# A change to a kernel

A Trainium2 kernel in raw Bass. Each change is traced through the code before it is run; then its result is given, and at the end why.

## The inputs

From the reference program:

~~~python
D_MODEL = 1024
BATCH = 1
SEQ = 256
DEPTH = 1
GRID_W = 64
CTX_LEN = 256
D_MIX = D_MODEL
D_POOL = D_MIX // 2
POOL_WINDOWS = (2, 4, 8, 16)
POOL_GW = D_POOL // len(POOL_WINDOWS)
D_ATTN = D_MIX - D_POOL
NA_HEADS = 8
NA_HEAD_DIM = D_ATTN // NA_HEADS
NA_KH_MAX = 8
NA_KW = 16
D_IN = D_POOL + 3 * D_ATTN
PEER_HEADS = 8
PEER_NKEYS = 128
PEER_N_EXPERTS = PEER_NKEYS * PEER_NKEYS
PEER_TOPK = 16
PEER_DKEY = 256
PEER_TOKEN_BLOCK = 128
N_MOD = 6
EPS = 1e-6
HG_HEADS = 8
HG_DK = 128
HG_DV = 128
HG_WIDTH = HG_HEADS * HG_DK
HG_VWIDTH = HG_HEADS * HG_DV
HG_CHUNK = 64
NSA_HEADS = 16
NSA_KV = 4
NSA_GROUP = NSA_HEADS // NSA_KV
NSA_DH = 64
NSA_WIDTH = NSA_HEADS * NSA_DH
NSA_KVW = NSA_KV * NSA_DH
CMP_LEN = 32
CMP_STRIDE = 16
CMP_HIDDEN = 256
SEL_BLOCK = 64
SEL_TOPK = 16
WINDOW = 512
Q_BLOCK = 64
ROPE_THETA = 500000.0
ROPE_DIM = NSA_DH // 4
D_FF = 4 * D_MODEL
PLE_DIM = 256
NEG = -1e30
N_IN = int(sum(IN_SIZES))
_drawn_inputs = setup_inputs
def setup_inputs(seed=0):
    out = dict(first_inputs(seed))
    for name, value in second_inputs(seed + 1).items():
        if name != "x":
            out[name + "_2"] = value
    return out
def setup_inputs(seed=0):
    import zlib
    import numpy as np
    out = dict(_drawn_inputs(seed))
    spreads = {}
    factors = {'ada_b': 3.403, 'norm1_g': 3.552, 'na_rpb': 8.0, 'cmp_pe_k_2': 8.0, 'norm2_g': 3.219}
    for name, (base, spread) in spreads.items():
        noise = np.random.default_rng([zlib.crc32(name.encode()), seed]).standard_normal(out[name].shape)
        drawn = base * np.exp(spread * noise) if base else spread * noise
        out[name] = jnp.asarray(drawn.astype(out[name].dtype))
    for name, factor in factors.items():
        out[name] = (out[name] * factor).astype(out[name].dtype)
    return out
~~~

## The kernel

This version passes the check below. Parts that the changes do not touch are left out, as marked.

~~~python
from contextlib import ExitStack
import math
import numpy as np
import concourse.bass as bass
from concourse import mybir
P = 128
T = 256
TT = T // P
D = 1024
C = D // P
RING = 4
UNIT = 2048
GRID = 64
KW = 16
NA_H = 8
DH = 64
HP = 16
# ... lines 18 to 24 stand in the diff
NSA_G = 4
EPS = 1e-6
NEG = -1e30
LEVELS = 7
F32 = mybir.dt.float32
U32 = mybir.dt.uint32
# ... lines 31 to 33 left out
AX = mybir.AxisListType
# ... lines 35 to 42 stand in the diff
    UNITS[_name] = _n
    _n += _count
N_UNITS = _n
# ... lines 46 to 67 left out
def constants():
    first = np.zeros((P, 2 * P + GRID), np.float32)
# ... lines 70 to 77 left out
        at, n = CONST2[name]
# ... lines 79 to 89 left out
    for base in (0, 64):
# ... lines 91 to 99 left out
        half = 1 << level
# ... lines 101 to 106 left out
    for g, w in enumerate((2, 4, 8, 16)):
        lo, hi = np.clip(t - w // 2, 0, T), np.clip(t + w // 2, 0, T)
        in_win = (t[:, None] >= lo[None, :]) & (t[:, None] < hi[None, :])
# ... lines 110 to 117 stand in the diff
        def sem(name):
            return stack.enter_context(nc.semaphore(name))
        ring = [sb(f"ring{s}", [P, UNIT]) for s in range(RING)]
        res = sb("res", [P, TT, D])
        act_t = sb("act_t", [P, C, T])
        cols = sb("cols", [P, N_COLS])
        c1 = sb("c1", [P, 2 * P + GRID])
        mod = sb("mod", [P, 6, C, 2])
        scale_t = sb("scale_t", [P, 3, C])
# ... lines 127 to 139 stand in the diff
                self.at = at
            def take(self, *shape):
                n = math.prod(shape)
                ap = arena[:, self.at:self.at + n]
                self.at += n
                assert self.at <= ARENA, self.at
                if len(shape) == 2:
                    return ap.rearrange("p (a b) -> p a b", a=shape[0])
                if len(shape) == 3:
                    return ap.rearrange("p (a b c) -> p a b c", a=shape[0], b=shape[1])
                return ap
        a1 = Area(0)
        hat = a1.take(TT, D)
        ctx_nat = a1.take(TT, D)
        ctx_t = a1.take(C, T)
# ... lines 155 to 170 left out
        a2 = Area(2048)
        pq_t = a2.take(HP, T)
        score = a2.take(TT, HP * NKEYS)
        rest = a2.take(HP * NKEYS)
        top = a2.take(TT, HP * TOPK)
        top_i = a2.take(TT, HP * TOPK)
# ... lines 177 to 204 stand in the diff
        vsw = a4.take(2, 512)
        gab = a4.take(8, 512)
# ... lines 207 to 218 left out
        hat3 = logf.rearrange("p h t -> p (h t)").rearrange("p (a b) -> p a b", a=TT)
# ... lines 220 to 242 left out
        a8 = Area(reuse)
# ... lines 244 to 250 stand in the diff
        emptied = [sem(f"bank_emptied{b}") for b in range(4)]
        sum_filled = [sem(f"sum_filled{b}") for b in range(4)]
        sum_emptied = [sem(f"sum_emptied{b}") for b in range(4)]
# ... lines 254 to 263 left out
        row_loaded = sem("row_loaded")
# ... lines 265 to 271 left out
        eps_ready = sem("eps_ready")
# ... lines 273 to 289 stand in the diff
        hg_pre = sem("hg_pre")
# ... lines 291 to 308 left out
        JOB = {}
        SUM = {}
        count = {"job": 0, "sum": 0}
        def jobs(name, n):
            JOB[name] = count["job"]
            count["job"] += n
# ... lines 315 to 321 stand in the diff
        NA_LAG_T, NA_LAG_V = 2, 3
# ... lines 323 to 335 left out
        WQ_KEY = []
        for k in range(8):
            WQ_KEY.append(("wq", k))
            if k in (2, 4, 6, 7):
                part = sum(step[0] == "key" for step in WQ_KEY) // TT
# ... lines 341 to 350 stand in the diff
            jobs(("level", n), 4)
        jobs(("level", 8), 2)
# ... lines 353 to 367 left out
        def bank(j):
            return psum[j % 4]
        def is_filled(eng, j):
            eng.wait_ge(filled[j % 4], j // 4 + 1)
        def is_emptied(eng, j):
            eng.wait_ge(emptied[j % 4], j // 4 + 1)
        def sum_bank(j):
            return psum[4 + j % 4]
        def sum_is_filled(eng, j):
            eng.wait_ge(sum_filled[j % 4], j // 4 + 1)
        def sum_is_emptied(eng, j):
            eng.wait_ge(sum_emptied[j % 4], j // 4 + 1)
# ... lines 380 to 391 left out
        AT_ITEMS = [(h // 2, t, h) for c in range(NSA_H // 2) for t in range(TT) for h in (2 * c, 2 * c + 1)]
        block = stack.enter_context(nc.Block())
        @block.sync
        def _(sp):
# ... lines 396 to 408 left out
            for s in range(N_UNITS % RING):
                sp.wait_ge(passed[s], N_UNITS // RING)
                sp.dma_start(ring[s][:], weights[N_UNITS // RING * RING + s]).then_inc(loaded[s], 16)
            for t in range(TT):
                sp.wait_ge(res_ready, 2 * 5 + t + 1)
                sp.dma_start(out[t * P:t * P + P, :], res[:, t, :]).then_inc(stored, 16)
# ... lines 415 to 421 stand in the diff
            pool.wait_ge(scale_ready, 1)
            pool.dma_start(poolw, pool_w).then_inc(poolw_loaded, 16)
            pool.dma_start(keys, keys_in).then_inc(keys_loaded, 16)
# ... lines 425 to 430 left out
# ... lines 431 to 438 stand in the diff
            pool.dma_start(pt, p_t).then_inc(const2_loaded, 16)
            for n in range(1, 4):
                pool.wait_ge(res_ready, 2 * (n + 2))
                pool.dma_start(row, rows_in[n:n + 1, :].broadcast_to([P, D])).then_inc(row_loaded, 16)
# ... lines 443 to 450 left out
        def _(pe):
            mm = nc.tensor.matmul
            def unit(u):
                pe.wait_ge(loaded[u % RING], 16 * (u // RING + 1))
                return ring[u % RING]
            def pass_previous(ins, u):
                if u:
                    ins.then_inc(passed[(u - 1) % RING], 1)
            def open_job(j):
                if j >= 4:
                    is_emptied(pe, j - 4)
                return bank(j)
            def open_sum(j):
                if j >= 4:
                    sum_is_emptied(pe, j - 4)
                return sum_bank(j)
# ... lines 467 to 484 left out
            def transposed_job(u, j, src, first=True):
                w = unit(u).rearrange("p (c n) -> p c n", c=C)
                b = open_job(j)
                for m in range(2):
                    for c in range(C):
                        last = mm(b[:, m * T:m * T + T], w[:, c, m * P:m * P + P], src[:, c, :],
                                  start=(c == 0), stop=(c == C - 1))
                        if first and m == 0 and c == 0:
                            pass_previous(last, u)
                last.then_inc(filled[j % 4], 1)
# ... lines 495 to 520 left out
            def transposes(name, src):
                for k in range(4):
# ... lines 523 to 528 left out
                    last.then_inc(filled[(JOB[name] + k) % 4], 1)
            def gate_rows(name, v):
                for k in range(2):
                    b = open_job(JOB[name] + k)
                    for m in range(4):
# ... lines 534 to 540 stand in the diff
# ... lines 541 to 549 left out
                def down(k, u, done, first, final):
# ... lines 551 to 553 left out
                    for r in range(2):
                        for t in range(TT):
                            for half in range(2):
# ... lines 557 to 562 left out
                                if final and r == 1:
                                    last.then_inc(sum_filled[s % 4], 1)
                    if not final:
                        last.then_inc(hid_used[k], 1)
# ... lines 567 to 586 stand in the diff
# ... lines 587 to 589 left out
                    if 0 <= k - NA_LAG_V < n:
                        values(k - NA_LAG_V)
# ... lines 592 to 598 stand in the diff
                    for z in range(2):
                        sum_weighted(2 * WEIGHED.index(u) + z, b, 4 * u + z, 2, None if z else before)\
                            .then_inc(weighted_used, 1)
# ... lines 602 to 608 stand in the diff
            pe.wait_ge(hat_ready, 2)
            transposes("ctx_t", ctx_nat)
# ... lines 611 to 614 left out
            for k in range(8):
# ... lines 616 to 620 left out
                elif k < 6:
                    transposed_job(u, j0 + 4 + 2 * (k - 4), act_t)
                    transposed_job(u, j0 + 5 + 2 * (k - 4), ctx_t, first=False)
                else:
# ... lines 625 to 631 stand in the diff
                    if k % 2 and z:
                        last.then_inc(sum_filled[SUM[f"ada{n}"] % 4], 1)
# ... lines 634 to 697 left out
            for step in WQ_KEY:
# ... lines 699 to 702 left out
                _, part, t = step
# ... lines 704 to 706 left out
                for m in range(4):
                    hp = 4 * part + m
# ... lines 709 to 758 stand in the diff
                is_emptied(pe, JOB["u_t"] + k)
# ... lines 760 to 763 left out
            hq, hk = hqf[:, 0:8, :], hqf[:, 8:16, :]
# ... lines 765 to 921 left out
# ... lines 922 to 928 stand in the diff
# ... lines 929 to 931 left out
        def _(act):
            fn = nc.scalar.activation
# ... lines 934 to 945 left out
            def evacuate(j, dst, scale=1.0, func=ACT.Copy):
                is_filled(act, j)
                fn(dst, bank(j)[:, :], func, scale=scale).then_inc(emptied[j % 4], 1)
# ... lines 949 to 957 left out
            def tokens_and_hidden(func, n, base):
                def raw(k, done):
                    act.wait_ge(hid_filled[k], done + 1)
                    act.wait_ge(hid_ready[k], done + 1)
                    fn(hidden[:, k, :], psum[k][:, :], func).then_inc(hid_raw[k], 1)
                with act.Fori(0, n // 2) as i:
                    raw(0, i + base)
                    raw(1, i + base)
# ... lines 966 to 1026 left out
            for step in WQ_KEY:
                if step[0] == "wq":
                    evacuate(JOB[step], flat2(pq_t[:, 2 * step[1]:2 * step[1] + 2, :]))
# ... lines 1030 to 1055 stand in the diff
            evacuate_scaled("u_t", act_t, lambda c: col("pre_mix", c), None)
            act.wait_ge(lb_ready, 1)
            fn(lbt[:, 1:3, :], lbt[:, 1:3, :], ACT.Exp).then_inc(lb_ready, 1)
# ... lines 1059 to 1147 left out
            def take_sums(name, dst, func=ACT.Copy):
                for k in range(4):
                    s = SUM[name] + k
                    sum_is_filled(act, s)
                    fn(dst[:, k // 2, (k % 2) * 512:(k % 2) * 512 + 512], sum_bank(s)[:, :], func)\
                        .then_inc(sum_emptied[s % 4], 1)
# ... lines 1154 to 1157 left out
            sum_squares(5, side, taken("w_out2"))
# ... lines 1159 to 1165 stand in the diff
            for k in (0, 2):
# ... lines 1167 to 1171 left out
        def _(dve):
            v = nc.vector
            chain = [0]
            def link(ins):
                chain[0] += 1
                ins.then_inc(dve_chain, 1)
                dve.wait_ge(dve_chain, chain[0])
# ... lines 1179 to 1186 stand in the diff
                dve.wait_ge(loaded[u % RING], 16 * (u // RING + 1))
# ... lines 1188 to 1219 left out
            def evacuate_scaled(name, dst, scale, shift):
                for k in (1, 3):
# ... lines 1222 to 1230 left out
                    last.then_inc(emptied[j % 4], 1)
# ... lines 1232 to 1239 stand in the diff
                        at = half * 512
                        v.tensor_tensor(scratch[:, t, at:at + 512], sum_bank(s)[:, :], rows[:, at:at + 512],
                                        ALU.mult).then_inc(sum_emptied[s % 4], 1)
                    for half in range(2):
                        sum_is_emptied(dve, SUM[name] + 2 * t + half)
                    v.tensor_tensor(res[:, t, :], res[:, t, :], scratch[:, t, :], ALU.add).then_inc(res_ready, 1)
            def products(n, base, used, factor):
                def one(k, pair, done):
                    dve.wait_ge(hid_raw[k], done + base + 1)
                    dve.wait_ge(hid_used[k], done + (used[k] + 1))
                    v.tensor_tensor(hidden[:, 2 + k, :], hidden[:, k, :], factor(k, pair), ALU.mult)\
                        .then_inc(hid_ready[k], 1)
                with dve.Fori(0, n // 2) as i:
                    one(0, 2 * i, i)
                    one(1, 2 * i + 1, i)
            dve.wait_ge(cols_loaded, 16)
            dve.wait_ge(silu_ready, 2)
            for k, u in enumerate(WEIGHED):
# ... lines 1258 to 1261 left out
                if k == 1:
                    dve.wait_ge(x_loaded, 16)
# ... lines 1264 to 1274 stand in the diff
            dve.wait_ge(scale_ready, 1)
# ... lines 1276 to 1312 left out
            def top16(values, left, n, width, best_of, index_of):
                one = lambda ap, k, w: ap[:, k * w:k * w + w]
# ... lines 1315 to 1324 left out
                link(last)
# ... lines 1326 to 1397 stand in the diff
            evacuate_scaled("u_t", act_t, lambda c: col("pre_mix", c), None)
# ... lines 1399 to 1401 left out
            v.tensor_tensor(lbt[:, 2, :], lg[:, 8:16], lbt[:, 0, :], ALU.subtract).then_inc(lb_ready, 1)
# ... lines 1403 to 1407 left out
            hq, hk = hqf[:, 0:8, :], hqf[:, 8:16, :]
# ... lines 1409 to 1586 left out
            def add_normed(n, src, r):
                for t in range(TT):
                    link(norm_gained(n, r, t, hat2, src))
                    add = v.tensor_tensor(res[:, t, :], res[:, t, :], hat2[:, t, :], ALU.add)
                    add.then_inc(res_ready, 1)
# ... lines 1592 to 1598 stand in the diff
# ... lines 1599 to 1601 left out
            for t in range(TT):
                v.tensor_tensor(merged[:, t, :], merged[:, t, :], side[:, t, :], ALU.mult).then_inc(merged_ready, 1)
            add_normed(8, merged, 3)
def column_units(w):
    return [w[:, n:n + 256].reshape(C, P, 256).transpose(1, 0, 2).reshape(P, UNIT) for n in range(0, w.shape[1], 256)]
def row_units_of(w):
    return [w[n:n + 256].reshape(2, P, D).transpose(1, 0, 2).reshape(P, UNIT) for n in range(0, w.shape[0], 256)]
def staggered(ups, downs):
    order = [ups[0], ups[1], downs[0]]
    for k in range(2, len(ups)):
        order += [ups[k], downs[k - 1]]
    return order + [downs[-1]]
def as_column(v):
    return v.reshape(-1, P).T
def kernel(**inputs):
# ... lines 1617 to 1621 left out
    first, second, band = constants()
    ada, w2 = a["ada_w"][0], a["w_in_2"][0]
# ... lines 1624 to 1633 stand in the diff
    ada_units = column_units(ada)
    stages = {
        "ada0": ada_units[0:4], "ada1": ada_units[4:8],
# ... lines 1637 to 1643 stand in the diff
        "ga": column_units(part("ga", 1024)), "gb": column_units(part("gb", 1024)),
# ... lines 1645 to 1650 left out
    weights = _np.empty((N_UNITS, P, UNIT), _np.float32)
    for name, first_unit in UNITS.items():
# ... lines 1653 to 1658 left out
    w2_in = _np.zeros((P, 2, 2, P), _np.float32)
# ... lines 1660 to 1665 left out
    data = {
        "weights": weights, "x": a["x"][0], "ctx_in": a["ctx"][0],
        "cols_in": _np.concatenate([as_column(small[n]) for n in COLS], 1),
# ... lines 1669 to 1674 stand in the diff
# ... lines 1675 to 1685 left out
~~~

## The check

Each version is built for the chip and then run in the instruction-level simulator with its race detector on. The run must end, and the outputs must be finite and agree with the reference within bounds. A version can fail by a data race, a semaphore race, a deadlock, NaN or inf, wrong values, a read of memory that it has not written, or a refusal by the build. The simulator fills memory that was never written with NaN and refuses most reads of bytes that still belong to an earlier tile.

## Change 1, to the kernel above

~~~diff
--- before.py
+++ after.py
@@ -18,7 +18,12 @@
 TOPK = 16
 PEER_H = 8
 NKEYS = 128
-EARLY = 14
+N_EXPERTS = NKEYS * NKEYS
+N_BUF = 11
+SLOTS = PEER_H * TOPK
+GROUP = 2
+RANK_STEPS = 24
+RANKED = RANK_STEPS - 1
 CMP = (T - 32) // 16 + 1
 HG_H = 8
 NSA_H = 16
@@ -35,8 +40,7 @@
 UNITS = {}
 _n = 0
 for _name, _count in (("ada0", 4), ("ada1", 4), ("w_in", 24), ("band", 1), ("w_out", 4),
-                      ("wq", 8), ("u_first", EARLY), ("v_first0", EARLY), ("v_first1", EARLY),
-                      ("peer", 2 * (NKEYS // 2 - EARLY)),
+                      ("wq", 8),
                       ("hq_hf", 8), ("hi_hg", 8), ("nsa_t", 8), ("vs_vw", 2), ("ga", 4), ("branch_a", 4),
                       ("wk1", 2), ("wv1", 2), ("gb", 4), ("branch_b", 4), ("w_out2", 4),
                       ("ple", 1), ("mlp", 32), ("ple_gate", 4)):
@@ -110,8 +114,8 @@
         band[g] = np.where(in_win, 1.0 / (hi - lo)[None, :], 0.0) - np.eye(T)
     band = band.reshape(4, TT, P, T).transpose(2, 1, 0, 3).reshape(P, UNIT)
     return first, second, np.ascontiguousarray(band.astype(np.float32))
-def build(nc, weights, x, ctx_in, cols_in, rows_in, gnorm_in, const1, const2, rpb, pool_w, keys_in, gate_w,
-          pe_t, w2_in, p_t, out):
+def build(nc, weights, x, ctx_in, cols_in, rows_in, gnorm_in, const1, const2, rpb, pool_w, keys_in, experts,
+          gate_w, pe_t, w2_in, p_t, out):
     with ExitStack() as stack:
         def sb(name, shape, dt=F32):
             return stack.enter_context(nc.sbuf_tensor(name, shape, dt))
@@ -127,13 +131,12 @@
         eps = sb("eps", [P, 2])
         silu_c = sb("silu_c", [P, C, 2])
         stat = sb("stat", [P, 9, 3, TT])
-        hk_t = sb("hk_t", [P, 3, T])
-        early_gates = sb("early_gates", [P, 4, 2, 2 * EARLY])
+        row = sb("row", [P, D])[:, :]
         hidden = sb("hidden", [P, 4, 512])
         ident = c1[:, 0:P]
         iota = c1[:, P:2 * P]
         win_mask = c1[:, 2 * P:]
-        ARENA = 32850
+        ARENA = 35600
         arena = sb("arena", [P, ARENA])
         class Area:
             def __init__(self, at):
@@ -177,28 +180,32 @@
         top_if = a2.take(TT, HP * TOPK)
         cand = a2.take(UNIT)
         cand_rest = a2.take(UNIT)
+        pick = cand_rest
         best = a2.take(TT, P)
         best_i = a2.take(P)
         part_a = a2.take(P)
         part_af = a2.take(P)
-        pick = a2.take(UNIT)
         chosen = a2.take(3, P)
-        soft = a2.take(4, PEER_H)
-        a2_end = a2.at
-        a3 = Area(0)
-        dense = a3.take(NKEYS, T)
-        LATE = NKEYS - 2 * EARLY
-        assert EARLY % 2 == 0 and EARLY < T // 16
-        early = dense[:, NKEYS - 2 * EARLY:, :]
-        keys = arena[:, NKEYS * T - HP * NKEYS:NKEYS * T]
-        assert a2_end <= (NKEYS - 2 * EARLY) * T
-        onehot = hidden.rearrange("p a b -> p (a b)")
-        junk = onehot.rearrange("p (t d) -> p t d", t=TT)
-        gate_row2 = act_t.rearrange("p c t -> p (c t)")[:, 0:D]
+        expert = a2.take(TT, P)
+        soft = a2.take(TT, P)
+        soft_sum = a2.take(2, PEER_H)
+        dots = a2.take(TT, P)
+        gelus = a2.take(TT, P)
+        factors = a2.take(TT, P)
+        gate_row2 = a2.take(D)
+        BUF_AT = a2.at
+        bufs = [arena[:, n * UNIT:n * UNIT + UNIT] for n in range(3)]
+        bufs += [arena[:, BUF_AT + n * UNIT:BUF_AT + n * UNIT + UNIT] for n in range((ARENA - BUF_AT) // UNIT)]
+        bufs.append(act_t.rearrange("p c t -> p (c t)"))
+        assert len(bufs) == N_BUF, len(bufs)
+        keys = bufs[-2]
+        assert BUF_AT + (N_BUF - 5) * UNIT >= a1.at
+        junk = hidden.rearrange("p a b -> p (a b)").rearrange("p (t d) -> p t d", t=TT)
+        gated = cand.rearrange("p (t d) -> p t d", t=TT)
+        diag = sb("diag", [P, 4, P])
         a4 = Area(0)
         c2 = a4.take(N_CONST2)
         gnorm = a4.take(P)
-        row = a4.take(D)
         hqf = a4.take(16, T)
         hig = a4.take(8, 512)
         nsa_t = a4.take(16, T)
@@ -244,7 +251,8 @@
         merged = a8.take(TT, D)
         side = a8.take(TT, D)
         hat2 = a8.take(TT, D)
-        psum = [stack.enter_context(nc.psum_tensor(f"bank{b}", [P, 512], F32)) for b in range(8)]
+        banks = stack.enter_context(nc.psum_tensor("bank", [P, 8 * 512], F32))
+        psum = [banks[:, b * 512:b * 512 + 512] for b in range(8)]
         loaded = [sem(f"unit_loaded{s}") for s in range(RING)]
         passed = [sem(f"unit_passed{s}") for s in range(RING)]
         filled = [sem(f"bank_filled{b}") for b in range(4)]
@@ -273,17 +281,20 @@
         hat_ready = sem("hat_ready")
         res_ready = sem("res_ready")
         dve_chain = sem("dve_chain")
-        onehot_ready = [sem(f"onehot_ready{h}") for h in range(4)]
-        early_ready = [sem(f"early_ready{h}") for h in range(4)]
-        tokens_filled = [sem(f"tokens_filled{h}") for h in range(4)]
-        tokens_placed = [sem(f"tokens_placed{h}") for h in range(4)]
+        gathered = [sem(f"gathered{n}") for n in range(N_BUF)]
+        freed = [sem(f"freed{n}") for n in range(N_BUF)]
+        expert_ready = sem("expert_ready")
+        dots_ready = sem("dots_ready")
+        gelu_ready = sem("gelu_ready")
+        factor_ready = sem("factor_ready")
+        diag_ready = sem("diag_ready")
         hid_filled = [sem(f"hid_filled{h}") for h in range(2)]
         hid_raw = [sem(f"hid_raw{h}") for h in range(2)]
         hid_ready = [sem(f"hid_ready{h}") for h in range(2)]
         hid_used = [sem(f"hid_used{h}") for h in range(2)]
         na_neg_ready = sem("na_neg_ready")
         na_norm = sem("na_norm")
-        chosen_ready = sem("chosen_ready")
+        soft_done = sem("soft_done")
         soft_ready = sem("soft_ready")
         soft_exp = sem("soft_exp")
         lb_ready = sem("lb_ready")
@@ -315,7 +326,7 @@
         def sums(name, n):
             SUM[name] = count["sum"]
             count["sum"] += n
-        jobs("ada01", 1), jobs("x_t", 4), jobs("ctx_t", 4), jobs("w_in", 12)
+        sums("ada01", 1), jobs("x_t", 4), jobs("ctx_t", 4), jobs("w_in", 12)
         for v in range(2, 6):
             sums(f"ada{v}", 1)
         jobs("pool", 2), jobs("pool_y", 2), jobs("gate1", 2)
@@ -341,10 +352,10 @@
                 WQ_KEY += [("key", part, t) for t in range(TT)]
         for step in WQ_KEY:
             jobs(step, 1)
-        for t in range(TT):
-            jobs(("u_first", t), EARLY // 2), jobs(("hk", t), 1)
+        jobs("gate2", 2), jobs("h2_nat", 4)
+        assert JOB["h2_nat"] % 4 == 0
         sums("peer", 4)
-        jobs("gate2", 2), jobs("u_t", 4)
+        jobs("u_t", 4)
         jobs("hq_hf", 8), jobs("hi_hg", 8)
         for n in range(8):
             jobs(("nsa_t", n), 1)
@@ -415,7 +426,7 @@
             sp.wait_ge(stored, 32)
         @block.gpsimd
         def _(pool):
-            for turn in (*tokens_filled, *tokens_placed, *hid_ready, *hid_used):
+            for turn in (*hid_ready, *hid_used):
                 pool.sem_inc(turn, 1)
             nc.gpsimd.memset(eps[:, 0:1], EPS).then_inc(eps_ready, 1)
             nc.gpsimd.memset(ones, 1.0).then_inc(ones_ready, 1)
@@ -431,8 +442,23 @@
             flat = bias.rearrange("p t h (i c) -> p (t h i) c", c=GRID)
             nc.gpsimd.tensor_tensor(flat, flat, win_mask.unsqueeze(1).broadcast_to([P, 64, GRID]), ALU.add)\
                 .then_inc(bias_masked, 1)
+            pool.dma_start(row, rows_in[0:1, :].broadcast_to([P, D])).then_inc(row_loaded, 16)
+            for part in range(4):
+                for t in range(TT):
+                    is_emptied(pool, JOB["key", part, t])
+            for k in range(4):
+                is_filled(pool, JOB["h2_nat"] + k)
+            for t in range(TT):
+                pool.wait_ge(expert_ready, t + 1)
+                for k in range(SLOTS):
+                    n = t * SLOTS + k
+                    if n >= N_BUF:
+                        pool.wait_ge(freed[n % N_BUF], n // N_BUF)
+                    pool.indirect_dma_start(
+                        bufs[n % N_BUF], None, experts,
+                        bass.IndirectOffsetOnAxis(expert[:, t, k:k + 1].bitcast(U32), 0),
+                        bounds_check=N_EXPERTS - 1, oob_is_err=False).then_inc(gathered[n % N_BUF], 16)
             pool.wait_ge(res_ready, 4)
-            pool.dma_start(row, rows_in[0:1, :].broadcast_to([P, D])).then_inc(row_loaded, 16)
             pool.dma_start(c2, const2).then_inc(const2_loaded, 16)
             pool.dma_start(gnorm, gnorm_in.broadcast_to([P, P])).then_inc(const2_loaded, 16)
             pool.dma_start(gw, gate_w).then_inc(const2_loaded, 16)
@@ -534,7 +560,7 @@
                         last = mm(b[:, m * P:m * P + P], mod[:, v, 4 * k + m, 0:1].broadcast_to([P, P]), ident,
                                   start=True, stop=True)
                     last.then_inc(filled[(JOB[name] + k) % 4], 1)
-            def mlp_like(first_unit, n, src, base, s0, begun=False, before_last=lambda: None):
+            def mlp(first_unit, n, src, s0):
                 def up(k, u, done):
                     slot, rnd = u
                     pe.wait_ge(loaded[slot], 16 * (rnd + 1))
@@ -567,20 +593,17 @@
                 def at(k, i=0):
                     u = first_unit + k
                     return u % RING, u // RING + i
-                if not begun:
-                    for k in range(4):
-                        open_sum(s0 + k)
-                up(0, at(0), base)
-                up(1, at(1), base)
-                down(0, at(2), base, not begun, False)
+                for k in range(4):
+                    open_sum(s0 + k)
+                up(0, at(0), 0)
+                up(1, at(1), 0)
+                down(0, at(2), 0, True, False)
                 with pe.Fori(0, n // 2 - 1) as i:
-                    up(0, at(3, i), i + (base + 1))
-                    down(1, at(4, i), i + base, False, False)
-                    up(1, at(5, i), i + (base + 1))
-                    down(0, at(6, i), i + (base + 1), False, False)
-                pe.wait_ge(hid_ready[1], base + n // 2 + 1)
-                before_last()
-                down(1, at(2 * n - 1), base + n // 2 - 1, False, True)
+                    up(0, at(3, i), i + 1)
+                    down(1, at(4, i), i, False, False)
+                    up(1, at(5, i), i + 1)
+                    down(0, at(6, i), i + 1, False, False)
+                down(1, at(2 * n - 1), n // 2 - 1, False, True)
             def attention(name, n, scores, transpose, values, between=lambda k: None):
                 for k in range(n + NA_LAG_V):
                     if k < n:
@@ -592,7 +615,7 @@
                     between(k)
             pe.wait_ge(silu_ready, 2)
             pe.wait_ge(ones_ready, 1)
-            b = open_job(JOB["ada01"])
+            b = open_sum(SUM["ada01"])
             before = None
             for u in ADA_ORDER:
                 if u in WEIGHED:
@@ -602,7 +625,7 @@
                 else:
                     last = adaln_unit(u, b, before)
                 before = u
-            last.then_inc(filled[JOB["ada01"] % 4], 1)
+            last.then_inc(sum_filled[SUM["ada01"] % 4], 1)
             pe.wait_ge(c1_loaded, 16)
             pe.wait_ge(hat_ready, 1)
             transposes("x_t", hat)
@@ -625,7 +648,7 @@
                     natural_job(u, j0 + 8 + 2 * (k - 6), act_t)
                     natural_job(u, j0 + 9 + 2 * (k - 6), ctx_t, first=False)
                 n = 2 + k // 2
-                b = sum_bank(SUM[f"ada{n}"])
+                b = open_sum(SUM[f"ada{n}"])
                 for z in range(2):
                     part = 2 * (k % 2) + z
                     last = sum_weighted(FIRST_WEIGHED + 2 * k + z, b, 2 * part, 1, ada_unit(n, part) - 1)
@@ -709,50 +732,30 @@
                     last = mm(b[:, m * P:m * P + P], pq_t[:, hp, t * P:t * P + P], keys[:, hp * P:hp * P + P],
                               start=True, stop=True)
                 last.then_inc(filled[j % 4], 1)
+            gate_rows("gate2", 5)
             for t in range(TT):
-                for k in range(EARLY // 2):
-                    transposed_job(UNITS["u_first"] + EARLY // 2 * t + k, JOB["u_first", t] + k, act_t)
-                b = open_job(JOB["hk", t])
-                pe.wait_ge(chosen_ready, t + 1)
-                for m in range(3):
-                    last = nc.tensor.transpose(b[:, m * P:m * P + P], chosen[:, m, :], ident)
-                last.then_inc(filled[JOB["hk", t] % 4], 1)
-            for k in range(4):
-                is_emptied(pe, JOB["hk", 1] - k)
-            def place(pair, i):
-                pe.wait_ge(onehot_ready[pair], i + 1)
-                pe.wait_ge(tokens_placed[pair], i + 1)
-                for n in (2 * pair, 2 * pair + 1):
-                    last = mm(psum[pair][:, n % 2 * P:n % 2 * P + P], onehot[:, n * P:n * P + P],
-                              onehot[:, D + n * P:D + n * P + P], start=True, stop=True)
-                last.then_inc(tokens_filled[pair], 1)
-            def early_down(k, t, r, half):
-                u = UNITS[f"v_first{t}"] + k
-                w = unit(u)
-                last = mm(sum_bank(SUM["peer"] + 2 * t + half)[:, :], early[:, 2 * k + r, t * P:t * P + P],
-                          w[:, r * D + half * 512:r * D + half * 512 + 512], start=(k == 0 and r == 0), stop=False)
-                if r == 0 and half == 0:
-                    pass_previous(last, u)
-            TURNS = T // 8
-            with pe.Fori(0, TURNS // 2) as i:
-                for pair in range(4):
-                    place(pair, i)
+                for half in range(2):
+                    b = open_job(JOB["h2_nat"] + 2 * t + half)
+                    for m in range(4):
+                        last = nc.tensor.transpose(b[:, m * P:m * P + P], act_t[:, 4 * half + m, t * P:t * P + P],
+                                                   ident)
+                    last.then_inc(filled[(JOB["h2_nat"] + 2 * t + half) % 4], 1)
             for k in range(4):
                 open_sum(SUM["peer"] + k)
-            for i in range(TURNS // 2, TURNS):
-                for pair in range(4):
-                    place(pair, i)
-                    k = i - TURNS // 2 - 1
-                    if 0 <= k < EARLY:
-                        early_down(k, 0, pair // 2, pair % 2)
-            for pair in range(4):
-                pe.wait_ge(early_ready[pair], 1)
-            for k in range(EARLY):
-                for r in range(2):
+            for t in range(TT):
+                for k in range(SLOTS):
+                    n = t * SLOTS + k
+                    pe.wait_ge(diag_ready, n + 1)
                     for half in range(2):
-                        early_down(k, 1, r, half)
-            mlp_like(UNITS["peer"], NKEYS // 2 - EARLY, act_t, 0, SUM["peer"], begun=True,
-                     before_last=lambda: gate_rows("gate2", 5))
+                        s = SUM["peer"] + 2 * t + half
+                        last = mm(sum_bank(s), diag[:, n % 4, :], bufs[n % N_BUF][:, D + half * 512:D + half * 512 + 512],
+                                  start=(k == 0), stop=(k == SLOTS - 1))
+                        if k == SLOTS - 1:
+                            last.then_inc(sum_filled[s % 4], 1)
+                    if k < SLOTS - 1:
+                        last.then_inc(freed[n % N_BUF], 1)
+                sum_is_filled(pe, SUM["peer"] + 2 * t + 1)
+                pe.sem_inc(freed[n % N_BUF], 1)
             pe.wait_ge(hat_ready, 4)
             transposes("u_t", hat3)
             for k in range(4):
@@ -922,7 +925,7 @@
             transposes("v_t", hat2)
             for k in range(4):
                 is_emptied(pe, JOB["v_t"] + k)
-            mlp_like(UNITS["mlp"], 16, act_t, (NKEYS // 2 - EARLY) // 2, SUM["mlp"])
+            mlp(UNITS["mlp"], 16, act_t, SUM["mlp"])
             pe.wait_ge(res_ready, 2 * 5)
             transposes("h_t", res)
             for k in range(4):
@@ -1030,26 +1033,31 @@
                 else:
                     _, part, t = step
                     evacuate(JOB[step], score[:, t, part * 512:part * 512 + 512])
-            for t in range(TT):
-                for k in range(EARLY // 2):
-                    n = EARLY // 2 * t + k
-                    evacuate(JOB["u_first", t] + k, flat2(early[:, 2 * n:2 * n + 2, :]), func=ACT.Gelu)
-                act.wait_ge(soft_ready, t + 1)
-                fn(chosen[:, 2, :], chosen[:, 2, :], ACT.Exp).then_inc(soft_exp, 1)
-                j = JOB["hk", t]
-                is_filled(act, j)
-                fn(hk_t[:, :, t * P:t * P + P], bank(j)[:, 0:3 * P].rearrange("p (a b) -> p a b", a=3), ACT.Copy)\
-                    .then_inc(emptied[j % 4], 1)
-            with act.Fori(0, T // 8) as i:
-                for pair in range(4):
-                    act.wait_ge(tokens_filled[pair], i + 2)
-                    g = psum[pair][:, 0:2 * P].rearrange("p (t j) -> p t j", t=2)
-                    fn(early_gates[:, pair], g[:, :, LATE:], ACT.Copy)
-                    fn(dense[:, 0:LATE, bass.ds(i * 8 + 2 * pair, 2)].rearrange("p j t -> p t j"),
-                       g[:, :, 0:LATE], ACT.Copy).then_inc(tokens_placed[pair], 1)
-            tokens_and_hidden(ACT.Gelu, NKEYS // 2 - EARLY, 0)
             for k in range(2):
                 evacuate(JOB["gate2"] + k, gate_row2[:, k * 512:k * 512 + 512])
+            def softmax_exp(t):
+                act.wait_ge(soft_ready, t + 1)
+                fn(soft[:, t, :], soft[:, t, :], ACT.Exp).then_inc(soft_exp, 1)
+            softmax_exp(0)
+            for t in range(TT):
+                act.wait_ge(soft_done, t + 1)
+                for g in range(SLOTS // GROUP):
+                    n = (t * SLOTS) // GROUP + g
+                    at = slice(g * GROUP, g * GROUP + GROUP)
+                    act.wait_ge(dots_ready, GROUP * (n + 1))
+                    fn(gelus[:, t, at], dots[:, t, at], ACT.Gelu).then_inc(gelu_ready, 1)
+                    act.wait_ge(gelu_ready, n + 1)
+                    for k in range(g * GROUP, g * GROUP + GROUP):
+                        fn(factors[:, t, k:k + 1], gelus[:, t, k:k + 1], ACT.Copy, scale=soft[:, t, k:k + 1])\
+                            .then_inc(factor_ready, 1)
+                    for k in range(g * GROUP, g * GROUP + GROUP):
+                        m = t * SLOTS + k
+                        act.wait_ge(factor_ready, m + 1)
+                        if m >= 4:
+                            act.wait_ge(freed[(m - 4) % N_BUF], (m - 4) // N_BUF + 1)
+                        fn(diag[:, m % 4, :], ident, ACT.Copy, scale=factors[:, t, k:k + 1]).then_inc(diag_ready, 1)
+                    if t == 0 and g == RANKED:
+                        softmax_exp(1)
             load_root()
             sum_squares(3, res, residual(2))
             sum_squares(4, res, residual(3))
@@ -1159,7 +1167,7 @@
             sum_squares(6, res, residual(4))
             evacuate_scaled("v_t", act_t, lambda c: col("pre_mlp", c), None)
             take_sums("ple", merged)
-            tokens_and_hidden(ACT.Relu, 16, (NKEYS // 2 - EARLY) // 2)
+            tokens_and_hidden(ACT.Relu, 16, 0)
             load_root()
             take_sums("mlp", side)
             sum_squares(7, side, taken("mlp"))
@@ -1179,8 +1187,7 @@
             def flat(ap):
                 return ap.rearrange("p a b -> p (a b)")
             def add_bias(n):
-                j = JOB["ada01"]
-                return v.tensor_tensor(mod[:, n], bank(j)[:, 16 * n:16 * n + 16].rearrange("p (c z) -> p c z", z=2),
+                return v.tensor_tensor(mod[:, n], sum_bank(SUM["ada01"])[:, 16 * n:16 * n + 16].rearrange("p (c z) -> p c z", z=2),
                                        cols[:, COLS["ada_b"][0] + 8 * n:COLS["ada_b"][0] + 8 * n + 8]
                                        .unsqueeze(2).broadcast_to([P, C, 2]), ALU.add)
             def weigh(n, u, z):
@@ -1232,8 +1239,8 @@
             def evacuate(j, dst):
                 is_filled(dve, j)
                 v.tensor_copy(dst, bank(j)[:, :]).then_inc(emptied[j % 4], 1)
-            def add_gated(name, rows, scratch):
-                for t in range(TT):
+            def add_gated(name, rows, scratch, tiles=range(TT)):
+                for t in tiles:
                     for half in range(2):
                         s = SUM[name] + 2 * t + half
                         sum_is_filled(dve, s)
@@ -1264,11 +1271,11 @@
                     norm(0, res, hat)
             dve.wait_ge(ctx_loaded, 16)
             norm(1, ctx_nat, ctx_nat)
-            j = JOB["ada01"]
-            is_filled(dve, j)
+            s = SUM["ada01"]
+            sum_is_filled(dve, s)
             add_bias(0)
-            add_bias(1).then_inc(emptied[j % 4], 1)
-            is_emptied(dve, j)
+            add_bias(1).then_inc(sum_emptied[s % 4], 1)
+            sum_is_emptied(dve, s)
             for z in range(2):
                 last = v.scalar_tensor_tensor(scale_t[:, z, :], mod[:, 1, :, z], 1.0, colset("norm1_g"), ALU.add, ALU.mult)
             last.then_inc(scale_ready, 1)
@@ -1326,72 +1333,101 @@
                 for k in range(n):
                     last = v.max_index(u32(half(index_of, k, 1)), half(best_of, k, 1), one(left, k, width))
                 link(last)
-            for _, part, t in (step for step in WQ_KEY if step[0] == "key"):
-                is_emptied(dve, JOB["key", part, t])
-                at = slice(4 * part * TOPK, 4 * part * TOPK + 4 * TOPK)
-                top16(score[:, t, part * 512:part * 512 + 512], rest[:, part * 512:part * 512 + 512], 4, NKEYS,
-                      top[:, t, at], top_i[:, t, at])
-            link(v.tensor_copy(flat(top_if), u32(flat(top_i))))
+            def best_eight(values, best_of, index_of, left, n, width, z, heads):
+                one = lambda ap, k: ap[:, k * width:k * width + width]
+                half = lambda ap, k: ap[:, k * TOPK + 8 * z:k * TOPK + 8 * z + 8]
+                for k in heads:
+                    last = v.max_index(u32(half(index_of, k)), half(best_of, k), one(values, k))
+                    if z == 0:
+                        last = v.match_replace(one(left, k), half(best_of, k), one(values, k), -3.0e38)
+                return last
+            def eight_max(values, best_of, width, z, heads):
+                for k in heads:
+                    last = v.max(best_of[:, k * TOPK + 8 * z:k * TOPK + 8 * z + 8], values[:, k * width:k * width + width])
+                return last
+            def rank(t, step):
+                wide = [P, PEER_H, TOPK, TOPK]
+                if step < 8:
+                    part, z = step // 2, step % 2
+                    at = slice(4 * part * TOPK, 4 * part * TOPK + 4 * TOPK)
+                    if z == 0:
+                        is_emptied(dve, JOB["key", part, t])
+                    first, left = score[:, t, part * 512:part * 512 + 512], rest[:, part * 512:part * 512 + 512]
+                    link(eight_max(left if z else first, top[:, t, at], NKEYS, z, range(4)))
+                    link(best_eight(left if z else first, top[:, t, at], top_i[:, t, at], left, 4, NKEYS, z, range(4)))
+                elif step == 8:
+                    link(v.tensor_copy(top_if[:, t, :], u32(top_i[:, t, :])))
+                    tv = top[:, t, :].rearrange("p (h z k) -> p h z k", z=2, k=TOPK)
+                    link(v.tensor_tensor(cand.rearrange("p (h a b) -> p h a b", h=PEER_H, a=TOPK),
+                                         tv[:, :, 0, :].unsqueeze(3).broadcast_to(wide),
+                                         tv[:, :, 1, :].unsqueeze(2).broadcast_to(wide), ALU.add))
+                elif step == 9:
+                    link(eight_max(cand, best[:, t, :], TOPK * TOPK, 0, range(PEER_H)))
+                elif step < 13:
+                    heads = (range(0, 3), range(3, 6), range(6, 8))[step - 10]
+                    link(best_eight(cand, best[:, t, :], best_i, cand_rest, PEER_H, TOPK * TOPK, 0, heads))
+                elif step == 13:
+                    link(eight_max(cand_rest, best[:, t, :], TOPK * TOPK, 1, range(PEER_H)))
+                elif step < 16:
+                    heads = (range(0, 4), range(4, 8))[step - 14]
+                    link(best_eight(cand_rest, best[:, t, :], best_i, cand_rest, PEER_H, TOPK * TOPK, 1, heads))
+                elif step < 22:
+                    z, turn = (step - 16) // 3, (step - 16) % 3
+                    op, by = (ALU.logical_shift_right, 4) if z == 0 else (ALU.bitwise_and, 15)
+                    pick3 = pick.rearrange("p (q a) -> p q a", a=TOPK)
+                    if turn == 0:
+                        link(v.tensor_scalar(u32(part_a), u32(best_i), by, None, op))
+                        link(v.tensor_copy(part_af, u32(part_a)))
+                        link(v.tensor_tensor(pick3, part_af.unsqueeze(2).broadcast_to([P, P, TOPK]),
+                                             iota[:, 0:TOPK].unsqueeze(1).broadcast_to([P, P, TOPK]), ALU.is_equal))
+                    elif turn == 1:
+                        ti = top_if[:, t, :].rearrange("p (h z k) -> p h z k", z=2, k=TOPK)
+                        pick4 = pick.rearrange("p (h k a) -> p h k a", h=PEER_H, k=TOPK)
+                        link(v.tensor_tensor(pick4, pick4, ti[:, :, z, :].unsqueeze(2).broadcast_to(wide), ALU.mult))
+                    else:
+                        link(v.tensor_reduce(chosen[:, z, :], pick3, AX.X, ALU.add))
+                elif step == 22:
+                    link(v.scalar_tensor_tensor(chosen[:, 2, :], chosen[:, 0, :], float(NKEYS), chosen[:, 1, :],
+                                                ALU.mult, ALU.add))
+                    v.tensor_copy(u32(expert[:, t, :]), chosen[:, 2, :]).then_inc(expert_ready, 1)
+                    v.tensor_tensor(weights8(t), best8(t), best8(t)[:, :, 0:1].broadcast_to([P, PEER_H, TOPK]),
+                                    ALU.subtract).then_inc(soft_ready, 1)
+                else:
+                    dve.wait_ge(soft_exp, t + 1)
+                    link(v.tensor_reduce(soft_sum[:, 0, :], weights8(t), AX.X, ALU.add))
+                    link(v.reciprocal(soft_sum[:, 1, :], soft_sum[:, 0, :]))
+                    v.tensor_tensor(weights8(t), weights8(t),
+                                    soft_sum[:, 1, :].unsqueeze(2).broadcast_to([P, PEER_H, TOPK]), ALU.mult)\
+                        .then_inc(soft_done, 1)
+            best8 = lambda t: best[:, t, :].rearrange("p (h k) -> p h k", h=PEER_H)
+            weights8 = lambda t: soft[:, t, :].rearrange("p (h k) -> p h k", h=PEER_H)
+            def dot(t, k):
+                n = t * SLOTS + k
+                dve.wait_ge(gathered[n % N_BUF], 16 * (n // N_BUF + 1))
+                b = (JOB["h2_nat"] + 2 * t) % 4
+                if n >= 2:
+                    dve.wait_ge(dots_ready, n - 1)
+                v.scalar_tensor_tensor(junk[:, n % 2, :], bufs[n % N_BUF][:, 0:D], 1.0,
+                                              banks[:, b * 512:b * 512 + D], ALU.mult, ALU.mult,
+                                              accum_out=dots[:, t, k:k + 1]).then_inc(dots_ready, 1)
+            for step in range(RANK_STEPS):
+                rank(0, step)
             for t in range(TT):
-                tv = top[:, t, :].rearrange("p (h z k) -> p h z k", z=2, k=TOPK)
-                wide = [P, PEER_H, TOPK, TOPK]
-                link(v.tensor_tensor(cand.rearrange("p (h a b) -> p h a b", h=PEER_H, a=TOPK),
-                                     tv[:, :, 0, :].unsqueeze(3).broadcast_to(wide),
-                                     tv[:, :, 1, :].unsqueeze(2).broadcast_to(wide), ALU.add))
-                top16(cand, cand_rest, PEER_H, TOPK * TOPK, best[:, t, :], best_i)
-                if t:
-                    is_filled(dve, JOB["hk", 0])
-                for z in range(2):
-                    op, by = (ALU.logical_shift_right, 4) if z == 0 else (ALU.bitwise_and, 15)
-                    link(v.tensor_scalar(u32(part_a), u32(best_i), by, None, op))
-                    link(v.tensor_copy(part_af, u32(part_a)))
-                    pick3 = pick.rearrange("p (q a) -> p q a", a=TOPK)
-                    link(v.tensor_tensor(pick3, part_af.unsqueeze(2).broadcast_to([P, P, TOPK]),
-                                         iota[:, 0:TOPK].unsqueeze(1).broadcast_to([P, P, TOPK]), ALU.is_equal))
-                    ti = top_if[:, t, :].rearrange("p (h z k) -> p h z k", z=2, k=TOPK)
-                    pick4 = pick.rearrange("p (h k a) -> p h k a", h=PEER_H, k=TOPK)
-                    link(v.tensor_tensor(pick4, pick4, ti[:, :, z, :].unsqueeze(2).broadcast_to(wide), ALU.mult))
-                    link(v.tensor_reduce(chosen[:, z, :], pick3, AX.X, ALU.add))
-                bt = best[:, t, :].rearrange("p (h k) -> p h k", h=PEER_H)
-                ct = chosen[:, 2, :].rearrange("p (h k) -> p h k", h=PEER_H)
-                rows8 = [P, PEER_H, TOPK]
-                v.tensor_tensor(ct, bt, bt[:, :, 0:1].broadcast_to(rows8), ALU.subtract).then_inc(soft_ready, 1)
-                dve.wait_ge(soft_exp, t + 1)
-                link(v.tensor_reduce(soft[:, 0, :], ct, AX.X, ALU.add))
-                link(v.reciprocal(soft[:, 1, :], soft[:, 0, :]))
-                v.tensor_tensor(ct, ct, soft[:, 1, :].unsqueeze(2).broadcast_to(rows8), ALU.mult)\
-                    .then_inc(chosen_ready, 1)
-            for t in range(TT):
-                is_emptied(dve, JOB["hk", t])
-            def onehots(token, pair):
-                at = 2 * pair * P
-                v.tensor_tensor(onehot[:, at:at + 2 * P].rearrange("p (t n) -> p t n", t=2),
-                                iota.unsqueeze(1).broadcast_to([P, 2, P]),
-                                hk_t[:, 0, bass.ds(token + 2 * pair, 2)].unsqueeze(2).broadcast_to([P, 2, P]),
-                                ALU.is_equal)
-                for n in (2 * pair, 2 * pair + 1):
-                    one = bass.ds(token + n, 1)
-                    last = v.tensor_scalar(onehot[:, D + n * P:D + n * P + P], iota, hk_t[:, 1, one],
-                                           hk_t[:, 2, one], ALU.is_equal, ALU.mult)
-                last.then_inc(onehot_ready[pair], 1)
-            def times_early(token, pair):
-                at = early[:, :, bass.ds(token + 2 * pair, 2)].rearrange("p j t -> p t j")
-                return v.tensor_tensor(at, early_gates[:, pair], at, ALU.mult)
-            for pair in range(4):
-                onehots(0, pair)
-            with dve.Fori(1, T // 8) as i:
-                for pair in range(4):
-                    dve.wait_ge(tokens_filled[pair], i + 1)
-                    dve.wait_ge(tokens_placed[pair], i + 1)
-                    times_early(i * 8 - 8, pair)
-                    onehots(i * 8, pair)
-            for pair in range(4):
-                dve.wait_ge(tokens_placed[pair], T // 8 + 1)
-                times_early(T - 8, pair).then_inc(early_ready[pair], 1)
-            products(NKEYS // 2 - EARLY, 0, (0, 0), lambda k, pair: dense[:, bass.ds(pair * 2, 2), :])
-            for k in range(2):
-                is_emptied(dve, JOB["gate2"] + k)
-            add_gated("peer", gate_row2, hat3)
+                for half in range(2):
+                    is_filled(dve, JOB["h2_nat"] + 2 * t + half)
+                for g in range(SLOTS // GROUP):
+                    for k in range(g * GROUP, g * GROUP + GROUP):
+                        dot(t, k)
+                    if t == 0 and g < RANKED:
+                        rank(1, g)
+                    if t == 0 and g == RANKED + 1:
+                        rank(1, RANKED)
+                    if t == 1 and g == 8:
+                        add_gated("peer", gate_row2, gated, range(1))
+                dve.wait_ge(dots_ready, (t + 1) * SLOTS)
+                for half in range(2):
+                    dve.sem_inc(emptied[(JOB["h2_nat"] + 2 * t + half) % 4], 1)
+            add_gated("peer", gate_row2, gated, range(1, TT))
             for t in range(TT):
                 norm_gained(3, 0, t, res, res).then_inc(res_ready, 1)
             norm(4, res, hat3)
@@ -1592,7 +1628,7 @@
             add_normed(5, side, 1)
             norm(6, res, hat2)
             evacuate_scaled("v_t", act_t, lambda c: col("pre_mlp", c), None)
-            products(16, (NKEYS // 2 - EARLY) // 2, ((NKEYS // 2 - EARLY) // 2, (NKEYS // 2 - EARLY) // 2 - 1), lambda k, pair: hidden[:, k, :])
+            products(16, 0, (0, 0), lambda k, pair: hidden[:, k, :])
             add_normed(7, side, 2)
             for k in (1, 3):
                 evacuate(JOB["h_t"] + k, flat(act_t[:, 2 * k:2 * k + 2, :]))
@@ -1624,10 +1660,6 @@
     at = {"hq": 0, "hf": 1024, "hi": 2048, "hg": 3072, "nq": 4096, "kc": 5120, "vc": 5376, "ks": 5632,
           "vs": 5888, "kw": 6144, "vw": 6400, "gate": 6656, "ga": 6704, "gb": 7728}
     part = lambda name, n: w2[:, at[name]:at[name] + n]
-    experts_u = a["peer_u"][0].reshape(P, NKEYS // 2, 2, D).transpose(1, 3, 2, 0)
-    experts_v = a["peer_v"][0].reshape(P, NKEYS // 2, 2 * D).transpose(1, 0, 2)
-    us = [column_units(u.reshape(D, 256))[0] for u in experts_u]
-    late = NKEYS // 2 - EARLY
     def compress_units(w):
         w = w.reshape(2, 16, DH, 256).transpose(0, 2, 1, 3).reshape(P, 16 * 256)
         return [w[:, :UNIT], w[:, UNIT:]]
@@ -1637,7 +1669,6 @@
         "w_in": [u for k, w in enumerate(column_units(a["w_in"][0])) for u in (w, *ada_units[8 + 2 * k:10 + 2 * k])],
         "band": [band], "w_out": row_units_of(a["w_out"][0]),
         "wq": column_units(a["peer_wq"][0]),
-        "u_first": us[late:], "v_first0": list(experts_v[late:]), "v_first1": list(experts_v[late:]), "peer": staggered(us[:late], list(experts_v[:late])),
         "hq_hf": column_units(part("hq", 2048)), "hi_hg": column_units(part("hi", 2048)),
         "nsa_t": column_units(part("nq", 1024)) + [column_units(part(n, 256))[0] for n in ("kc", "vc", "ks", "kw")],
         "vs_vw": [column_units(part(n, 256))[0] for n in ("vs", "vw")],
@@ -1669,6 +1700,7 @@
         "rows_in": _np.stack([a["final_g"], a["norm_post_mix_2"][0], a["norm_post_mlp_2"][0], a["norm_ple_2"].reshape(-1)]),
         "gnorm_in": a["hg_gnorm_2"], "const1": first, "const2": second, "rpb": shifted,
         "pool_w": a["pool_w"][0].transpose(1, 0, 2), "keys_in": a["peer_keys"][0].reshape(HP, NKEYS, P).transpose(2, 0, 1).reshape(P, HP * NKEYS),
+        "experts": _np.concatenate([a["peer_u"][0], a["peer_v"][0]], 1),
         "gate_w": part("gate", 48).reshape(C, P, 48).transpose(1, 0, 2),
         "pe_t": pe, "w2_in": w2_in.reshape(P, 4 * P),
         "p_t": a["p_2"][0, 0].T.reshape(2, P, T).transpose(1, 0, 2),
~~~

### Trace

1. Hunks in diff order.
- Constants: `EARLY` goes; `N_BUF = 11`, `GROUP = 2`, `RANK_STEPS = 24` come; the early, late and peer ring units go.
- `build` gains `experts`.
- SBUF: `row` and `diag` get their own tensors, `hk_t` and `early_gates` go, `ARENA = 35600`. Area a2 is redrawn with eleven `bufs`; `keys` and `gate_row2` move.
- PSUM: one tensor, sliced into eight banks.
- Semaphores: `gathered`, `freed`, `expert_ready`, `dots_ready`, `gelu_ready`, `factor_ready`, `diag_ready`, `soft_done`.
- `ada01` becomes a sum; `h2_nat` is a new job set.
- Pool: early row load, 256 gathers.
- PE: transposes and diagonal matmuls; `mlp` loses `base` and `begun`.
- ACT: gelu, factors, diagonals.
- DVE: `rank`, `dot`, split `add_gated`.
- Host: `experts` array.

2. Space in a2. From 2048: `pq_t` to 6144, `score` 10240, `rest` 12288, three tops 13824, `cand` 15872, `cand_rest` 17920, `best` 18176, three 128-wide tiles 18560, `chosen` 18944, `expert` 19200, `soft` 19456, `soft_sum` 19472, `dots`, `gelus` and `factors` 20240, `gate_row2` 21264. (35600-21264)/2048 = 7 exactly, so 3+7+1 = 11 buffers; the assert holds. `keys = bufs[-2]` is 33552 to 35600, and an assert keeps it above a1.

3. Total SBUF per partition: arena 142400, ring 32768, `res`, `act_t` and `hidden` 8192 each, `row` 4096, `diag` 2048, `c1` 1280, `mod` 384, `stat` 216, small tiles 616. That makes 208384, plus `cols`. The Trainium skill's SBUF page gives about 208 KiB usable. The roughly 4,400 left hold `cols` up to about 1100 columns; it holds per-128 columns of bias and gain vectors, on the order of a hundred. It fits.

4. Does a gather overwrite something live? Buffers 0 to 2 cover arena 0 to 6144: `hat` and `pq_t`. Pool waits `is_emptied(pool, JOB["key", part, t])` for all eight, so the PE reads of `pq_t` and `keys` are over. Buffer 10 is `act_t`; Pool waits for all four `h2_nat` jobs filled, after the last PE read, with the `wq` jobs earlier on the same engine. The a1 regions fed stages that precede `wq`. Closed.

5. Slot reuse. Gather n=11 waits `freed[0] >= 1`; n=127 uses slot 6; n=138 waits `freed[6] >= 12`, since 127 is the twelfth use (127//11 = 11). That increment comes from `pe.sem_inc` after `sum_is_filled(pe, SUM["peer"] + 2 * t + 1)`, and thus after the last matmul completes. The skill's PSUM page warns that a sequencer increment alone is no completion signal; here the wait stands before it. For other k the second half's matmul carries the increment. The DVE read of the first half precedes through dots, gelu, factor and diag.

6. `gathered[n % N_BUF]` waits 16*(n//11+1). Only one gather per slot is in flight because of `freed`, so no partial counts mix. The DMA page's warning about a shared semaphore does not apply.

7. ACT chain. `fn(gelus...)` waits `dots_ready >= 2(n+1)`, then `gelu_ready`, then `factor_ready >= m+1`. Slot m%4 of `diag` waits `freed[(m-4)%11] >= (m-4)//11+1`: m=4 waits `freed[0] >= 1`, m=131 waits the hand-made increment of 127. No overwrite of a diagonal in use.

8. Can the second softmax deadlock? DVE issues `rank(1,22)` at g=22, raising `soft_ready` to 2. ACT runs `softmax_exp(1)` after group 23, which needs 48 dots. DVE waits `soft_exp >= 2` only after g=24, with 50 dots issued. Gather 49 needs `freed` of 38, reached through ACT group 19. No cycle.

9. PSUM reads. `JOB["h2_nat"] % 4 == 0` is asserted, though the count before it is partly left out. Token tile 0 reads banks 0 and 1, tile 1 banks 2 and 3, as one 1024-column read. The advanced page says trn2 can read several banks with one instruction. In `dot` only one input is PSUM. PE meanwhile writes banks 4 to 7. `emptied` is raised once per bank after `dots_ready >= 128(t+1)`, so `u_t` opens correctly.

10. The removed `is_emptied(dve, JOB["gate2"] + k)`: does DVE read `gate_row2` too early? `gate2` is the two jobs before `h2_nat`, and `h2_nat+2` and `+3` open only when those are emptied. DVE waits `is_filled` on both before t=1, and `add_gated` comes at g=8. That supplies the order.

11. Ranking. For z=0, `max`, link, then index and replace into `left`, link; z=1 works on `left`. `pick = cand_rest` is first written at step 16, after the linked step 15. `gated = cand` is written at t=1, g=8, after step 12 of tile 1. `expert` is below 16384, exact in fp32. Row order i*128+j matches the old reshape of `peer_u`. `junk` slot n%2 waits for dot n-2.

12. `ada01` as sum 0 takes bank 4; `ada5` is sum 4 and `open_sum` waits for `sum_emptied[0] >= 1`, given by `add_bias(1)`. DVE raises it before it needs `ada5`.

13. Ring: units now total 132, 33 rounds, remainder 0; the last `wq` unit is passed by the first `hq_hf` job. In `mlp`, base 0 agrees with `hid_ready` and `hid_used` starting at 1 and `products(16, 0, (0, 0), ...)`; the removed wait repeated the hand-over that `raw` and `products` keep, though the inner lines of `down` are left out.

14. `row`: loaded early into its own tensor; the next load waits `res_ready >= 6`, after `norm_gained(3)` has read it for both tiles. `c2` waits for 4, after both residual additions and hence after all gathers were consumed.

15. Matmul math: `diag.T @ v` scales each token's row by its factor; start at k=0, each half in its own bank. ACT's Copy takes a `[P,1]` scale; the skill states scale may be a pointer operand.

16. Forecast: no fault was found. The riskiest access is the gather into a slot whose last reader was k=127, closed by `sum_is_filled` before `pe.sem_inc`. The remaining risk lies in omitted lines that may name `ada01` or depend on job parity.

Verdict before the run: it passes the check (chance of passing: 79 in 100).

### Result

The version passed the check. It also gave the right result on a Trainium2 chip.

## Why change 1 passed

A near version failed with a data race:

~~~text
RaceCondition: Single-core race (core 0)
WRITE(hidden) without proper synchronization with prior op WRITE(hidden) which is DVE instruction #599, but this WRITE is only synchronized with DVE instructions through #596.
Prior Instruction I-8042 : DVE TensorScalarPtr wait:S[gathered2]>=80 out=[dt.float32@hidden_set:[[2048, 128], [1, 1024]], dt.float32@arena_set+19518:[[35600, 128], [1, 1]]] in=[dt.float32@arena_set+4096:[[35600, 128], [1, 1024]], 1, dt.float32@bank_set:[[4096, 128], [1, 1024]]] op0=AluOpType.mult reverse0=False op1=AluOpType.mult reverse1=False apply_transpose=False is_tensor_scalar_addr=False is_scalar_tensor_tensor=True is_tensor_tensor_scan=False negate_second_output=False 
[cut]
~~~

From that version to this one (the hunks that bear on the fault; one other is left out):

~~~diff
--- before.py
+++ after.py
@@ -755,4 +755,6 @@
                     if k < SLOTS - 1:
                         last.then_inc(freed[n % N_BUF], 1)
+                sum_is_filled(pe, SUM["peer"] + 2 * t + 1)
+                pe.sem_inc(freed[n % N_BUF], 1)
             pe.wait_ge(hat_ready, 4)
             transposes("u_t", hat3)
@@ -1043,5 +1045,5 @@
                     n = (t * SLOTS) // GROUP + g
                     at = slice(g * GROUP, g * GROUP + GROUP)
-                    act.wait_ge(dots_ready, n + 1)
+                    act.wait_ge(dots_ready, GROUP * (n + 1))
                     fn(gelus[:, t, at], dots[:, t, at], ACT.Gelu).then_inc(gelu_ready, 1)
                     act.wait_ge(gelu_ready, n + 1)
@@ -1408,7 +1406,9 @@
                 dve.wait_ge(gathered[n % N_BUF], 16 * (n // N_BUF + 1))
                 b = (JOB["h2_nat"] + 2 * t) % 4
-                return v.scalar_tensor_tensor(junk[:, n % 2, :], bufs[n % N_BUF][:, 0:D], 1.0,
+                if n >= 2:
+                    dve.wait_ge(dots_ready, n - 1)
+                v.scalar_tensor_tensor(junk[:, n % 2, :], bufs[n % N_BUF][:, 0:D], 1.0,
                                               banks[:, b * 512:b * 512 + D], ALU.mult, ALU.mult,
-                                              accum_out=dots[:, t, k:k + 1])
+                                              accum_out=dots[:, t, k:k + 1]).then_inc(dots_ready, 1)
             for step in range(RANK_STEPS):
                 rank(0, step)
@@ -1418,6 +1418,5 @@
                 for g in range(SLOTS // GROUP):
                     for k in range(g * GROUP, g * GROUP + GROUP):
-                        last = dot(t, k)
-                    last.then_inc(dots_ready, 1)
+                        dot(t, k)
                     if t == 0 and g < RANKED:
                         rank(1, g)
@@ -1426,5 +1425,5 @@
                     if t == 1 and g == 8:
                         add_gated("peer", gate_row2, gated, range(1))
-                dve.wait_ge(dots_ready, (t + 1) * SLOTS // GROUP)
+                dve.wait_ge(dots_ready, (t + 1) * SLOTS)
                 for half in range(2):
                     dve.sem_inc(emptied[(JOB["h2_nat"] + 2 * t + half) % 4], 1)
~~~

The tightest reuse is `junk`, two slots inside `hidden`. Dot n and dot n-2 write the same `junk[:, n % 2, :]` on DVE. Here `dve.wait_ge(dots_ready, n - 1)` requires dots 0 to n-2 complete, since every dot now carries `.then_inc(dots_ready, 1)`.

The near version had no such wait. Its message names a write to `hidden` by a DVE instruction that waits `S[gathered2]>=80` and whose accumulator goes to arena 19518. With `dots` starting at 19472 that is n=46: slot 2, fifth use, 16*5=80. The cut message does not name the second writer; it is likely dot 48.

Through g=22 a `rank(1, g)` with its `link` waits fell between groups and ordered earlier dots. Group 23 runs none, as `g < RANKED` fails and the other call comes at g=24. So 46 and 48 stood with only the `gathered` waits between them, and those do not cover the completion of dot 46. The message gives the checker's rule. The Trainium skill says the Vector drain between instructions is not a data-visibility fence.

The new unit of `dots_ready` is followed by `GROUP * (n + 1)` on ACT and `(t + 1) * SLOTS` on DVE. The added `pe.sem_inc(freed[n % N_BUF], 1)` also gives gather 138 its `freed[6] >= 12`; without it the twelfth increment would be missing, likely a hang. The near version lacked it too, but its message shows only the race.

The trace in hindsight. The deciding line is in step 11, "`junk` slot n%2 waits for dot n-2", closed in half a sentence without quoting the wait; this is where the near version raced. Step 16 instead ranked the slot last read at k=127 as riskiest; steps 5 and 7 close that correctly: slot 6, twelve uses, n=138 and m=131.

The recounts hold: 21264 and 7 arena buffers, 208384 bytes, 132 units, 48 and 50 dots. Step 3 guessed the width of `cols`, and step 13 rested on the omitted lines of `down`. The pass settles for the simulator that the build fits and the `mlp` hand-over holds; the reported chip run separately gave the right result.

To carry over. When dots on one engine alternate between two scratch slots, check that each write waits for the completion of the one two back, above all in iterations where the interleaved work with its own waits is skipped. If the semaphore's unit changes from group to dot, recount every waiter.
